# Start-up loading and splitting of the first weight chunk and first activation tiles, and the Vector engine's place for weight splits during the attention slots

A Trainium2 kernel in raw Bass, reviewed for correctness before it was run.

## The reference

~~~python
import math
import jax, jax.numpy as jnp
from jax import lax
import numpy as np
D_MODEL = 2048
BATCH = 1
SEQ = 256
DEPTH = 2
N_META = 16
GRID_W = 64
Q_BLOCK = 128
MIX_WIDTH = D_MODEL
BRANCH_W = MIX_WIDTH // 4
EPS = 1e-6
ROPE_THETA = 500000.0
AXIAL_THETA = 10000.0
A_V_DIM = 128
A_HEADS = BRANCH_W // A_V_DIM
A_QK_DIM = A_V_DIM // 2
A_ROT = A_QK_DIM // 4
B_HEAD_DIM = 128
B_HEADS = BRANCH_W // B_HEAD_DIM
B_KV_HEADS = B_HEADS // 2
C_V_DIM = 128
C_HEADS = BRANCH_W // C_V_DIM
C_NOPE = 128
C_ROPE = 64
C_Q_LORA = 3 * D_MODEL // 16
C_KV_LORA = D_MODEL // 8
POOL_WINDOWS = (2, 4, 8, 16)
D_GROUPS = len(POOL_WINDOWS)
D_GROUP_DIM = BRANCH_W // D_GROUPS
IN_SIZES = (
    A_HEADS * 2 * A_QK_DIM,
    A_HEADS * 2 * A_QK_DIM,
    A_HEADS * A_V_DIM,
    BRANCH_W,
    B_HEADS * B_HEAD_DIM,
    B_KV_HEADS * B_HEAD_DIM,
    B_KV_HEADS * B_HEAD_DIM,
    BRANCH_W,
    C_Q_LORA,
    C_KV_LORA,
    C_ROPE,
    BRANCH_W,
    BRANCH_W,
    BRANCH_W,
)
IN_COLS = sum(IN_SIZES)
kernel_name = 'hybrid_parallel_heads_encoder'
def rms_norm(x, w):
    x32 = x.astype(jnp.float32)
    y = x32 * lax.rsqrt(jnp.mean(x32 * x32, axis=-1, keepdims=True) + EPS)
    return (y * w.astype(jnp.float32)).astype(x.dtype)
def rope_table(pos, dim, theta):
    inv = theta ** (-jnp.arange(0, dim, 2, dtype=jnp.float32) / dim)
    ang = pos.astype(jnp.float32)[:, None] * inv[None, :]
    return jnp.cos(ang), jnp.sin(ang)
def apply_rope(x, cos, sin):
    half = x.shape[-1] // 2
    x1, x2 = x[..., :half], x[..., half:]
    c = cos.astype(x.dtype)
    s = sin.astype(x.dtype)
    return jnp.concatenate([x1 * c - x2 * s, x1 * s + x2 * c], axis=-1)
def softmax32(s, scale):
    return jax.nn.softmax(s.astype(jnp.float32) * scale, axis=-1)
def over_query_blocks(attend, qs):
    meta = tuple(q[:, :N_META] for q in qs)
    def to_blocks(q):
        b, l = q.shape[:2]
        n = (l - N_META) // Q_BLOCK
        return jnp.moveaxis(q[:, N_META:].reshape(b, n, Q_BLOCK, *q.shape[2:]), 1, 0)
    blocks = tuple(to_blocks(q) for q in qs)
    out = lax.map(lambda qb: attend(*qb), blocks)
    out = jnp.moveaxis(out, 0, 1)
    out = out.reshape(out.shape[0], -1, *out.shape[3:])
    return jnp.concatenate([attend(*meta), out], axis=1)
def diff_attention(q_raw, k_raw, v_raw, q_norm_w, k_norm_w, lam_params, subln_w, lambda_init, cos, sin):
    b, l = q_raw.shape[:2]
    q = rms_norm(q_raw.reshape(b, l, A_HEADS, 2, A_QK_DIM), q_norm_w)
    k = rms_norm(k_raw.reshape(b, l, A_HEADS, 2, A_QK_DIM), k_norm_w)
    c, s = cos[:, None, None, :], sin[:, None, None, :]
    q = jnp.concatenate([apply_rope(q[..., :A_ROT], c, s), q[..., A_ROT:]], axis=-1)
    k = jnp.concatenate([apply_rope(k[..., :A_ROT], c, s), k[..., A_ROT:]], axis=-1)
    v = v_raw.reshape(b, l, A_HEADS, A_V_DIM)
    lp = lam_params.astype(jnp.float32)
    lam = jnp.exp(jnp.sum(lp[0] * lp[1])) - jnp.exp(jnp.sum(lp[2] * lp[3])) + lambda_init
    scale = A_QK_DIM ** -0.5
    def attend(qb):
        p = softmax32(jnp.einsum('bqhmd,bkhmd->bhmqk', qb, k), scale)
        w = (p[:, :, 0] - lam * p[:, :, 1]).astype(v.dtype)
        return jnp.einsum('bhqk,bkhd->bqhd', w, v)
    o = over_query_blocks(attend, (q,))
    o = rms_norm(o, subln_w) * (1.0 - lambda_init)
    return o.reshape(b, l, BRANCH_W)
def axial_gqa(q_raw, k_raw, v_raw, q_norm_w, k_norm_w, cos_r, sin_r, cos_c, sin_c):
    b, l = q_raw.shape[:2]
    q = rms_norm(q_raw.reshape(b, l, B_HEADS, B_HEAD_DIM), q_norm_w)
    k = rms_norm(k_raw.reshape(b, l, B_KV_HEADS, B_HEAD_DIM), k_norm_w)
    v = v_raw.reshape(b, l, B_KV_HEADS, B_HEAD_DIM)
    half = B_HEAD_DIM // 2
    def axial(t):
        return jnp.concatenate([
            apply_rope(t[..., :half], cos_r[:, None, :], sin_r[:, None, :]),
            apply_rope(t[..., half:], cos_c[:, None, :], sin_c[:, None, :])], axis=-1)
    q, k = axial(q), axial(k)
    rep = B_HEADS // B_KV_HEADS
    scale = B_HEAD_DIM ** -0.5
    def attend(qb):
        bq, nq = qb.shape[:2]
        qg = qb.reshape(bq, nq, B_KV_HEADS, rep, B_HEAD_DIM)
        p = softmax32(jnp.einsum('bqgrd,bkgd->bgrqk', qg, k), scale).astype(v.dtype)
        return jnp.einsum('bgrqk,bkgd->bqgrd', p, v).reshape(bq, nq, BRANCH_W)
    return over_query_blocks(attend, (q,))
def latent_attention(cq_raw, ckv_raw, kr_raw, q_lat_w, kv_lat_w, w_uq, w_ukv, q_norm_w, k_norm_w, cos, sin):
    b, l = cq_raw.shape[:2]
    c_q = rms_norm(cq_raw, q_lat_w)
    c_kv = rms_norm(ckv_raw, kv_lat_w)
    q = jnp.einsum('blr,rn->bln', c_q, w_uq).reshape(b, l, C_HEADS, C_NOPE + C_ROPE)
    kv = jnp.einsum('blr,rn->bln', c_kv, w_ukv).reshape(b, l, C_HEADS, C_NOPE + C_V_DIM)
    q_nope = rms_norm(q[..., :C_NOPE], q_norm_w[:C_NOPE])
    q_rope = apply_rope(rms_norm(q[..., C_NOPE:], q_norm_w[C_NOPE:]), cos[:, None, :], sin[:, None, :])
    k_nope = rms_norm(kv[..., :C_NOPE], k_norm_w[:C_NOPE])
    v = kv[..., C_NOPE:]
    k_rope = apply_rope(rms_norm(kr_raw, k_norm_w[C_NOPE:]), cos, sin)
    scale = (C_NOPE + C_ROPE) ** -0.5
    def attend(qn, qr):
        s = (jnp.einsum('bqhd,bkhd->bhqk', qn, k_nope).astype(jnp.float32)
             + jnp.einsum('bqhd,bkd->bhqk', qr, k_rope).astype(jnp.float32))
        p = softmax32(s, scale).astype(v.dtype)
        return jnp.einsum('bhqk,bkhd->bqhd', p, v).reshape(qn.shape[0], qn.shape[1], BRANCH_W)
    return over_query_blocks(attend, (q_nope, q_rope))
def multiscale_pool(u, w_group, scale):
    b, l, _ = u.shape
    u32 = u.astype(jnp.float32)
    cs = jnp.concatenate([jnp.zeros((b, 1, BRANCH_W), jnp.float32), lax.cumsum(u32, axis=1)], axis=1)
    t = jnp.arange(l)
    outs = []
    for g, w in enumerate(POOL_WINDOWS):
        lo = jnp.clip(t - w // 2, 0, l)
        hi = jnp.clip(t + w - w // 2, 0, l)
        sl = slice(g * D_GROUP_DIM, (g + 1) * D_GROUP_DIM)
        csg = cs[..., sl]
        cnt = (hi - lo).astype(jnp.float32)[None, :, None]
        mean = (jnp.take(csg, hi, axis=1) - jnp.take(csg, lo, axis=1)) / cnt
        outs.append(mean - u32[..., sl])
    pooled = jnp.stack(outs, axis=2).astype(u.dtype)
    mixed = jnp.einsum('blgc,gcd->blgd', pooled, w_group).reshape(b, l, BRANCH_W)
    return mixed * scale
def hybrid_layer(x, norm_w, w_in, w_out, a_q_norm, a_k_norm, a_lambda, a_subln, b_q_norm, b_k_norm,
                 c_q_lat_norm, c_kv_lat_norm, c_w_uq, c_w_ukv, c_q_norm, c_k_norm, d_w_group, d_scale,
                 lambda_init, tabs):
    cos_a, sin_a, cos_r, sin_r, cos_c, sin_c, cos_m, sin_m = tabs
    h = rms_norm(x, norm_w)
    proj = jnp.einsum('bld,dn->bln', h, w_in)
    split_points = [int(v) for v in np.cumsum(IN_SIZES)[:-1]]
    (aq, ak, av, ag, bq, bk, bv, bg, cq, ckv, ckr, cg, du, dg) = jnp.split(proj, split_points, axis=-1)
    ya = diff_attention(aq, ak, av, a_q_norm, a_k_norm, a_lambda, a_subln, lambda_init, cos_a, sin_a)
    yb = axial_gqa(bq, bk, bv, b_q_norm, b_k_norm, cos_r, sin_r, cos_c, sin_c)
    yc = latent_attention(cq, ckv, ckr, c_q_lat_norm, c_kv_lat_norm, c_w_uq, c_w_ukv, c_q_norm, c_k_norm, cos_m, sin_m)
    yd = multiscale_pool(du, d_w_group, d_scale)
    y = jnp.concatenate([ya * jax.nn.silu(ag), yb * jax.nn.silu(bg),
                         yc * jax.nn.silu(cg), yd * jax.nn.silu(dg)], axis=-1)
    return x + jnp.einsum('bln,nd->bld', y, w_out)
def setup_inputs(seed: int = 0) -> dict:
    key = jax.random.key(seed)
    ks = jax.random.split(key, 24)
    f32 = jnp.float32
    def nrm(k, shape, scale):
        return jax.random.normal(k, shape, f32) * scale
    def gain(k, shape):
        return 1.0 + 0.02 * jax.random.normal(k, shape, f32)
    return {
        'x': nrm(ks[0], (BATCH, SEQ, D_MODEL), 1.0),
        'meta_tokens': nrm(ks[1], (N_META, D_MODEL), 1.0),
        'norm_w': gain(ks[2], (DEPTH, D_MODEL)),
        'w_in': nrm(ks[3], (DEPTH, D_MODEL, IN_COLS), D_MODEL ** -0.5),
        'w_out': nrm(ks[4], (DEPTH, MIX_WIDTH, D_MODEL), MIX_WIDTH ** -0.5),
        'a_q_norm': gain(ks[5], (DEPTH, A_QK_DIM)),
        'a_k_norm': gain(ks[6], (DEPTH, A_QK_DIM)),
        'a_lambda': nrm(ks[7], (DEPTH, 4, A_QK_DIM), 0.1),
        'a_subln': gain(ks[8], (DEPTH, A_V_DIM)),
        'b_q_norm': gain(ks[9], (DEPTH, B_HEAD_DIM)),
        'b_k_norm': gain(ks[10], (DEPTH, B_HEAD_DIM)),
        'c_q_lat_norm': gain(ks[11], (DEPTH, C_Q_LORA)),
        'c_kv_lat_norm': gain(ks[12], (DEPTH, C_KV_LORA)),
        'c_w_uq': nrm(ks[13], (DEPTH, C_Q_LORA, C_HEADS * (C_NOPE + C_ROPE)), C_Q_LORA ** -0.5),
        'c_w_ukv': nrm(ks[14], (DEPTH, C_KV_LORA, C_HEADS * (C_NOPE + C_V_DIM)), C_KV_LORA ** -0.5),
        'c_q_norm': gain(ks[15], (DEPTH, C_NOPE + C_ROPE)),
        'c_k_norm': gain(ks[16], (DEPTH, C_NOPE + C_ROPE)),
        'd_w_group': nrm(ks[17], (DEPTH, D_GROUPS, D_GROUP_DIM, D_GROUP_DIM), D_GROUP_DIM ** -0.5),
        'd_scale': gain(ks[18], (DEPTH, BRANCH_W)),
    }
def reference(x, meta_tokens, norm_w, w_in, w_out, a_q_norm, a_k_norm, a_lambda, a_subln, b_q_norm, b_k_norm,
              c_q_lat_norm, c_kv_lat_norm, c_w_uq, c_w_ukv, c_q_norm, c_k_norm, d_w_group, d_scale):
    b, n_tok, d = x.shape
    rows = n_tok // GRID_W
    l = N_META + n_tok
    h = jnp.concatenate([jnp.broadcast_to(meta_tokens[None].astype(x.dtype), (b, N_META, d)), x], axis=1)
    pos = jnp.arange(l, dtype=jnp.int32)
    cos_a, sin_a = rope_table(pos, A_ROT, ROPE_THETA)
    cos_m, sin_m = rope_table(pos, C_ROPE, ROPE_THETA)
    row_pos = jnp.concatenate([jnp.full((N_META,), -1, jnp.int32),
                               jnp.repeat(jnp.arange(rows, dtype=jnp.int32), GRID_W)])
    col_pos = jnp.concatenate([jnp.arange(N_META, dtype=jnp.int32),
                               jnp.tile(jnp.arange(GRID_W, dtype=jnp.int32), rows)])
    cos_r, sin_r = rope_table(row_pos, B_HEAD_DIM // 2, AXIAL_THETA)
    cos_c, sin_c = rope_table(col_pos, B_HEAD_DIM // 2, AXIAL_THETA)
    tabs = (cos_a, sin_a, cos_r, sin_r, cos_c, sin_c, cos_m, sin_m)
    for i in range(DEPTH):
        lambda_init = 0.8 - 0.6 * math.exp(-0.3 * i)
        h = hybrid_layer(h, norm_w[i], w_in[i], w_out[i], a_q_norm[i], a_k_norm[i], a_lambda[i], a_subln[i],
                         b_q_norm[i], b_k_norm[i], c_q_lat_norm[i], c_kv_lat_norm[i], c_w_uq[i], c_w_ukv[i],
                         c_q_norm[i], c_k_norm[i], d_w_group[i], d_scale[i], lambda_init, tabs)
    return h[:, N_META:]
_drawn_inputs = setup_inputs
def setup_inputs(seed=0):
    import zlib
    import numpy as np
    out = dict(_drawn_inputs(seed))
    spreads = {}
    factors = {'norm_w': 3.504,
     'a_q_norm': 8.0,
     'a_k_norm': 8.0,
     'a_subln': 30.103,
     'b_q_norm': 8.0,
     'b_k_norm': 8.0,
     'c_q_lat_norm': 8.0,
     'c_kv_lat_norm': 8.0,
     'c_q_norm': 8.0,
     'c_k_norm': 8.0,
     'd_scale': 8.0}
    for name, (base, spread) in spreads.items():
        noise = np.random.default_rng([zlib.crc32(name.encode()), seed]).standard_normal(out[name].shape)
        drawn = base * np.exp(spread * noise) if base else spread * noise
        out[name] = __import__('jax').numpy.asarray(drawn.astype(out[name].dtype))
    for name, factor in factors.items():
        out[name] = (out[name] * factor).astype(out[name].dtype)
    return out
~~~

## The kernel before

This version passed the check below.

Parts that the change does not touch are left out, as marked.

~~~python
import math
from contextlib import ExitStack
import numpy as np
from concourse import mybir
D_MODEL, SEQ, DEPTH, N_META, GRID_W = 2048, 256, 2, 16, 64
L = N_META + SEQ
EPS = 1e-6
KT = D_MODEL // 128
CK = 4
CHUNK = CK * 256
N_PAIRS = 23
O_PAIRS = D_MODEL // 256
U_CHUNKS = 5
LEAD_PAIRS = 4
SLOTS = 4 * N_PAIRS + U_CHUNKS + 4 * O_PAIRS
ENTRIES = (SLOTS + 1) // 2
RAW, RING, AHEAD = 3, 4, 3
WARM = 5
PAD = 16
OFF = dict(aq=0, ak=512, av=1024, ag=1536, bq=2048, bk=2560, bv=2816, bg=3072, cq=3584, ckv=3968,
           ckr=4224, cg=4288, du=4800, dg=5312)
PAIRS = [("cq", 0), ("ckv", 0), ("cqr", 2), ("cg", 0), ("cg", 2), ("du", 0), ("du", 2),
         ("aq", 0), ("ak", 0), ("av", 0), ("ag", 0), ("aq", 2), ("ak", 2), ("av", 2), ("ag", 2),
         ("bk", 0), ("bv", 0), ("bq", 0), ("bg", 0), ("bq", 2), ("bg", 2), ("dg", 0), ("dg", 2)]
PC = dict(norm=0, aq=16, ak=17, sub=18, bq=19, bk=21, cq=23, ckv=26, qn=28, qr=30, kn=31, kr=33, dsc=34,
          aq_turned=38, ak_turned=39, qr_turned=40, kr_turned=41)
N_PAR = 42
B_HEAD_AT = (0, 2, 1, 3)
PAIRED = ("bq", "bk", "qn", "kn")
N_MATS = 3 * 128
CC = dict(ident=0, ones=128, halves=256, edge=N_MATS,
          **{name: N_MATS + 64 + L * i
             for i, name in enumerate(("cos_a", "sin_a", "neg_b", "cos_b", "sin_b", "cos_c", "sin_c"))})
N_CONST = N_MATS + 64 + 7 * L
def lambda_init(layer):
    return 0.8 - 0.6 * math.exp(-0.3 * layer)
UP_TILES = (2, 2, 2, 4, 3)
def pair_slot(p):
    return 4 * p + (U_CHUNKS if p >= LEAD_PAIRS else 0)
def pair_end(layer, p):
    return 6 + p if layer == 0 and p < 2 else pair_slot(p) + 3
def out_end(n):
    return pair_slot(N_PAIRS) + (6 + n if n < 2 else 4 * n + 3)
# ... lines 44 to 48 left out
def summed_with(layer, i):
    tiles = query_tiles(layer)
    if tiles[-1][1] < 128 and i >= len(tiles) - 2:
        return len(tiles) - 2, len(tiles) - 1
    return i, i
OUT_ORDER = (0, 2, 1, 3)
FIRST_STEP = {("c", 0): (5, 3), ("c", 2): (7, 3), ("a", 0): (10, 2), ("a", 1): (12, 1), ("a", 2): (14, 1),
              ("a", 3): (16, 1), ("b", 0): (19, -1), ("b", 2): (21, 0)}
GATE_LATER = {("cg", 0): 5, ("cg", 1): 6, ("cg", 2): 0, ("cg", 3): 2, ("ag", 0): 0, ("ag", 1): 2, ("ag", 2): 2,
              ("ag", 3): 1, ("bg", 0): 0, ("bg", 1): 2, ("bg", 2): 0, ("bg", 3): 1, ("dg", 0): 0, ("dg", 1): 2,
              ("dg", 2): 0, ("dg", 3): 1}
def score_steps(layer):
    n = len(query_tiles(layer))
    first = {key: pair_slot(p) + more for key, (p, more) in FIRST_STEP.items()}
    return [(s0 + 2 * i, b, h, i) for (b, h), s0 in first.items() for i in range(n)]
AT_TENSOR = dict(chunk=0.5, score=0.515, lat_stat=0.595, xsum=0.6, rope_stat=0.6, sub_stat=0.6, mix=0.605, pv=0.61,
                 p_turn=0.863, v_turn=1.817)
AT_SCALAR = dict(rope_fin=-0.166, lat_fin=0.07, mix_out=0.09, lat_pre=0.097, sub_fin=0.1, rope_pre=0.11,
                 y_split=0.66, xscale=0.283, sub_pre=0.439, x_out=0.55, p_out=0.56, gate=0.65, s_exp=0.579,
                 lift=0.6, up_out=0.705, up_next=0.715, split=0.71, x_square=0.72, y_gate=0.73, y_lat=0.74, lam_exp=0.793, v_out=1.297)
AT_VECTOR = dict(sq_sum=0.2, rope_mid=0.25, rope_turn=0.65, s_max=-0.418, lam_dot=-0.35, sub_fin=-0.345, rope_fin=-0.34, lat_fin=0.055, head_out=0.17,
                 y_split=0.75, pool=0.266, xscale=0.283, gate=0.7, s_scale=0.491, x_out=0.512, rescale=0.55,
                 x_add=0.614, split=0.71, lam_out=0.82, y_gate=0.76, y_lat=0.72)
MOVED = {**{("lift", l, 3, 0): -0.55 for l in range(DEPTH)}, **{("split", l, 18): -0.98 for l in range(DEPTH)},
         ("split", 1, 56): 0.54, ("lift", 1, 2, 1): 0.49, ("lift", 0, 22, 0): -0.39, ("split", 1, 102): 0.87,
         ("rescale", 0, 20, 1): 1.01, ("split", 1, 101): 0.95}
def make_plan(at_engine):
    plan = []
    def at(slot, stage):
        kind = {"gate": "y_gate", "lat_fin": "y_lat"}.get(stage[1], "y_split") if stage[0] == "y_split" else stage[0]
        if kind in at_engine:
            plan.append((slot + at_engine[kind] + MOVED.get(stage, 0), len(plan), stage))
    for n in (0, 1):
        plan += [(-11, 2 * n, ("split_half", n)), (-11, 2 * n + 1, ("x_half", n))]
    for n in (0, 1):
        plan.append((-8 + n, 0, ("second_half", n)))
    for s in range(2, AHEAD + 1):
        plan.append((-10 + 2 * s, 0, ("split", 0, s)))
    plan += [(-5, 0, ("x_first", 0, 1)), (-3, 0, ("x_first", 0, 2)), (2.9, 0, ("x_first", 0, 3))]
    for g in range(DEPTH * SLOTS):
        at(g, ("chunk", *divmod(g, SLOTS)))
        if AHEAD < g + AHEAD < DEPTH * SLOTS:
            at(g, ("split", *divmod(g + AHEAD, SLOTS)))
    for l in range(DEPTH):
        g0 = l * SLOTS
        if l == 0:
            for c in range(4):
                at(c + 5, ("x_square", l, c))
            for n in range(3):
                at(n + 7, ("x_add", l, n))
            for n, stage in enumerate(("lam_dot", "lam_exp", "lam_out")):
                at(10 + n, (stage, l))
        at(g0 + (2 if l else 10), ("xsum", l))
        at(g0 + (3 if l else 11), ("xscale", l))
        for p, (kind, i0) in enumerate(PAIRS):
            end = g0 + pair_end(l, p)
            for j in (0, 1):
                at(end, ("lift", l, p, j))
                at(end if l else max(11, end), ("rescale", l, p, j))
                s = end + 1 + j
# ... lines 109 to 132 left out
        s = g0 + pair_slot(3)
        for n, key in enumerate(("cq", "ckv")):
            at(s + n, ("lat_pre", l, key))
            at(s + n, ("sq_sum", "lat", l, key))
# ... lines 137 to 143 left out
        for c in range(U_CHUNKS):
            for j in range(UP_TILES[c]):
                at(s + 4 + c, ("up_next" if c < 3 and j else "up_out", l, c, j))
        posts = [("qn", 0), ("kn", 0), ("qr", 0), ("qr", 1), ("qn", 1), ("kn", 1)]
        for n, (key, i) in enumerate(posts):
            s = g0 + pair_slot(4) + 1 + n + (2 if i else 0)
            at(s, ("rope_pre", l, key, i, None))
# ... lines 151 to 188 left out
def build(nc, xt, w_stream, params, lam_rows, consts, out):
    F32, F32R = mybir.dt.float32, mybir.dt.float32r
    ALU, ACT, AX = mybir.AluOpType, mybir.ActivationFunctionType, mybir.AxisListType
    ctx = ExitStack()
    def sb(name, shape, dt=F32):
        return ctx.enter_context(nc.sbuf_tensor(name, shape, dt))
    def bank(name):
        return ctx.enter_context(nc.psum_tensor(name, [128, 512], F32))
    def sem(name):
        return ctx.enter_context(nc.semaphore(name))
# ... lines 199 to 244 left out
    LATENT = {"cq": (0, 3), "ckv": (3, 2)}
    SCALE = {"a": 64 ** -0.5, "b": 128 ** -0.5, "c": 192 ** -0.5}
# ... lines 247 to 250 left out
    def v_columns(head):
        c = 256 * (head % 2) + 128 * (head // 2)
        return slice(c, c + 128)
    def square_store(c):
        return (q_st, k_st, g_st)[c][:, :, :] if c < 3 else probs[:, :, :, :].rearrange("p a b t -> p (a b) t")
    def place_in_p_t(l, i):
        first = summed_with(l, i)[0]
        return sum(nq for _, nq in query_tiles(l)[first:i])
    def summed_tile(l, i):
        first, last = summed_with(l, i)
        return query_tiles(l)[first][0], sum(nq for _, nq in query_tiles(l)[first:last + 1])
    def pair_view(t, n):
        w = max(n, 128)
        return t[:, 0:2 * w].rearrange("p (m q) -> p m q", m=2)[:, :, 0:n]
    s_const, s_par, s_lam, s_dw = sem("s_const"), sem("s_par"), sem("s_lam"), sem("s_dw")
    s_x = [sem(f"s_x{i}") for i in range(4)]
    s_first = [sem(f"s_first{i}") for i in range(4)]
    s_half, s_x_half = sem("s_half"), sem("s_x_half")
    half_hi, half_lo, warm_zero = sem("half_hi"), sem("half_lo"), sem("warm_zero")
    second_hi, second_lo = sem("second_hi"), sem("second_lo")
    s_tab = sem("s_tab")
    s_raw = [sem(f"s_raw{i}") for i in range(RAW)]
    s_stored = sem("s_stored")
    hi_ready, lo_ready, chunk_done = sem("hi_ready"), sem("lo_ready"), sem("chunk_done")
    tile_done = sem("tile_done")
    lifted = sem("lifted")
    scaled = sem("scaled")
    up_taken = sem("up_taken")
    xt_taken = sem("xt_taken")
    sq_x = sem("sq_x")
    h_hi_ready, h_ready = sem("h_hi_ready"), sem("h_ready")
    acc_ready = sem("acc_ready")
    pre_done, stat_done, rn_ready, fin_done = sem("pre_done"), sem("stat_done"), sem("rn_ready"), sem("fin_done")
    turned_v, v_ready = sem("turned_v"), sem("v_ready")
# ... lines 285 to 290 left out
    act_own, dve_own = sem("act_own"), sem("dve_own")
    lam_ready, lam_exp = sem("lam_ready"), sem("lam_exp")
    tails_zero = sem("tails_zero")
    summed, rotated = sem("summed"), sem("rotated")
# ... lines 295 to 299 left out
    def chunk_size(s):
        kind, a, _ = chunk_kind(0, s)
        return 768 if kind == "up" and a < 3 else CHUNK
    def chunk_kind(l, s):
        if l == 0 and s < 8:
            return "in", s % 2, s // 2
        u0 = pair_slot(3) + 4
# ... lines 307 to 319 left out
    for l in range(DEPTH):
        for s in range(SLOTS):
# ... lines 322 to 328 left out
            for m in members:
                n_taken[m[0]] += 1
                tile_no[(l, *m)] = n_tile
                if m[0] == "out" and m[1] == 1:
                    side[n_tile] = (l, m[2])
                if l == 0 and m[0] == "in" and m[1] == 1:
# ... lines 335 to 464 left out
    o_before, n_o, sums_before = [], 0, [0]
    for k, (l, n, _, b, h, i) in enumerate(steps):
        o_before.append(n_o)
        done = i == summed_with(l, i)[1]
        n_o += 1 if done and (b != "a" or i == len(query_tiles(l)) - 1) else 0
        sums_before.append(sums_before[-1] + done)
    def needs_of(branch, h):
        return {"a": [("aq", h), ("ak", h)],
# ... lines 473 to 503 left out
                    tile_sem[(l, kind, a, j)] = (tile_done, n_mid)
                else:
                    tile_sem[(l, kind, a, j)] = (chunk_done, g)
    def bank_of(tile):
        if tile in side:
            l, j = side[tile]
            return (t_ps, o_ps)[j] if l is None else (norm_ps, swap_ps)[j]
        return dense[tile % 2]
    def wait_tile(eng, l, kind, a, j):
        which, n = tile_sem[(l, kind, a, j)]
        eng.wait_ge(which, n)
        return bank_of(tile_no[(l, kind, a, j)])
    block = ctx.enter_context(nc.Block())
    @block.sync
    def _(sp):
        for n in (0, 1):
            at = slice(CHUNK // 2 * n, CHUNK // 2 * n + CHUNK // 2)
            sp.dma_start(raw[:, 0, at], w_stream[0, :, at]).then_inc(s_first[0] if n else s_half, 16)
            sp.dma_start(x[:, 2 * n:2 * n + 2, :], xt[:, 2 * n:2 * n + 2, :]).then_inc(s_x[0] if n else s_x_half, 16)
        for c in range(1, 4):
            at = slice(CHUNK * (c % 2), CHUNK * (c % 2) + CHUNK)
            sp.dma_start(raw[:, c // 2, at], w_stream[c // 2, :, at]).then_inc(s_first[c], 16)
            if c != 2:
                q = (c + 1) // 2
                sp.dma_start(x[:, 4 * q:4 * q + 4, :], xt[:, 4 * q:4 * q + 4, :]).then_inc(s_x[q], 16)
        for e in range(2, DEPTH * ENTRIES):
            if e >= RAW:
                l, n = divmod(e - RAW, ENTRIES)
                s_last = 2 * n + 1 - (1 if 2 * n + 1 >= u_end else 0)
                if 2 * n + 1 == u_end:
                    s_last = u_end - 1
                sp.wait_ge(lo_ready, l * SLOTS + s_last + 1)
            if e % ENTRIES == 0 and e:
                l = e // ENTRIES
                sp.wait_ge(mixed_ps, 4 * l)
                sp.dma_start(d_w[:, :], consts[:, N_CONST + 512 * l:N_CONST + 512 * l + 512]).then_inc(s_dw, 16)
            sp.dma_start(raw[:, e % RAW, :], w_stream[e, :, :]).then_inc(s_raw[e % RAW], 16)
            if e == 2:
                sp.dma_start(x[:, 12:16, :], xt[:, 12:16, :]).then_inc(s_x[3], 16)
            if e == 5:
                sp.dma_start(lam_in, lam_rows).then_inc(s_lam, 16)
                sp.dma_start(con[:, 0:N_MATS], consts[:, 0:N_MATS]).then_inc(s_const, 16)
            if e == 6:
                sp.dma_start(con[:, N_MATS:N_CONST], consts[:, N_MATS:N_CONST]).then_inc(s_tab, 16)
                sp.dma_start(d_w[:, :], consts[:, N_CONST:N_CONST + 512]).then_inc(s_dw, 16)
        q0 = first_query(DEPTH - 1)
        for n in range(O_PAIRS):
            sp.wait_ge(xt_taken, 2 * O_PAIRS * (DEPTH - 1) + 2 * n + 2)
            sp.dma_start(out[:, 2 * n:2 * n + 2, :], x[:, 2 * n:2 * n + 2, q0:L]).then_inc(s_stored, 16)
        sp.wait_ge(s_stored, 16 * O_PAIRS)
    @block.tensor
    def _(pe):
        def warm_up(_):
            pe.wait_ge(warm_zero, 1)
            for _ in range(WARM):
                nc.tensor.matmul(s_ps[0][:, 0:L], g_st[:, 0, 0:128], g_st[:, 1, :], start=True, stop=True)
# ... lines 560 to 563 left out
        def bank_for(tile):
            if tile in side:
                l, j = side[tile]
                if l is None:
                    pass
                elif j == 0:
# ... lines 570 to 578 left out
        def chunk(l, s):
            kind, a, b = chunk_kind(l, s)
            g = l * SLOTS + s
            hi, lo = w_hi[:, g % RING, :], w_lo[:, g % RING, :]
            if g == 0:
                first_chunk(hi, lo).then_inc(chunk_done, 1)
                return
            pe.wait_ge(*((second_lo, 1) if g == 1 else (lo_ready, g + 1)))
            if kind == "up":
                mm = up_chunk(l, a, hi, lo)
            else:
                xhi, xlo = (h_hi, h_lo) if kind == "in" else (y_hi, y_lo)
                for j in (0, 1):
                    t0 = tile_from(l, PAIRS[a][0], j) if kind == "in" else first_query(l)
                    tile = tile_no[(l, kind, a, j)]
                    ps = bank_for(tile) if b == 0 else bank_of(tile)
                    for k in range(CK):
                        kt = CK * (OUT_ORDER[b] if kind == "out" else b) + k
                        if a == 0 and j == 0 and kind == "in":
                            pe.wait_ge(h_ready, KT * l + kt + 1)
                        if a == 0 and j == 0 and kind == "out":
                            if OUT_ORDER[b] == 3:
                                pe.wait_ge(y_ready, y_count[(l, 3, k)])
                            elif k == 0:
                                pe.wait_ge(y_ready, y_count[(l, OUT_ORDER[b])])
                        if g == 1 and j == 0 and k == CK // 2:
                            pe.wait_ge(lo_ready, 2)
                        c = 256 * k + 128 * j
                        mm = three(ps[:, 0:L - t0], hi[:, c:c + 128], lo[:, c:c + 128],
                                   xhi[:, kt, t0:L], xlo[:, kt, t0:L], b + k == 0, (b, k) == (3, CK - 1))
                    if b == 3 and j == 0:
                        mm.then_inc(tile_done, 1)
            mm.then_inc(chunk_done, 1)
        def first_chunk(hi, lo):
            for k in range(CK):
                if k == 0:
                    pe.wait_ge(half_lo, 1)
                if k == CK // 2:
                    pe.wait_ge(lo_ready, 1)
                pe.wait_ge(h_ready, k + 1)
                for j in (0, 1):
                    c = 256 * k + 128 * j
                    mm = three(dense[j][:, 0:L], hi[:, c:c + 128], lo[:, c:c + 128],
                               h_hi[:, k, :], h_lo[:, k, :], k == 0, False)
            return mm
        def up_chunk(l, c, hi, lo):
            if c == 0:
                pe.wait_ge(y_ready, y_count[(l, "cq")])
            if c == 3:
                pe.wait_ge(y_ready, y_count[(l, "ckv")])
            q0 = first_query(l)
            for j in range(up_tiles(c)):
                ps = bank_for(tile_no[(l, "up", c, j)])
                if c < 3:
                    for k in range(3):
                        w = slice(256 * k + 128 * j, 256 * k + 128 * j + 128)
                        mm = three(ps[:, 0:L - q0], hi[:, w], lo[:, w],
                                   y_hi[:, k, q0:L], y_lo[:, k, q0:L], k == 0, k == 2)
                elif c == 3:
                    for k in range(2):
                        w = slice(512 * k + 128 * j, 512 * k + 128 * j + 128)
                        mm = three(ps[:, 0:L], hi[:, w], lo[:, w],
                                   y_hi[:, 3 + k, :], y_lo[:, 3 + k, :], k == 0, k == 1)
                else:
                    for odd in (0, 1):
                        n = 128 if j < 2 else (16, 32)[odd]
                        t = long_blocks(odd)[j] if j < 2 else (256, -16)[odd]
                        for k in range(2):
                            yhi, ylo = (y[:, 2 + k:4 + k, :].rearrange("p k t -> p (k t)")[:, L + t:L + t + n]
                                        for y in (y_hi, y_lo))
                            w = slice(512 * k + 256 * odd, 512 * k + 256 * odd + 256)
                            mm = three(ps[0:n, 256 * odd:256 * odd + 256], yhi, ylo, hi[:, w], lo[:, w],
                                       k == 0, k == 1)
# ... lines 652 to 697 left out
        def score(l, n):
# ... lines 699 to 710 left out
            if branch == "c":
                parts.append((c_st[:, 6 + h // 2, :], c_st[:, 5, :]))
            for n_part, (queries, keys) in enumerate(parts):
                for m in (0, 1):
                    half = slice(64 * m, 64 * m + 64)
                    mm = nc.tensor.matmul(s_ps[m][0:nq, 0:L], queries[half, q:q + nq], keys[half, :],
                                          start=n_part == 0, stop=n_part == len(parts) - 1)
            mm.then_inc(scores_ready, 1)
        def p_turn(l, n):
# ... lines 720 to 723 left out
            if k:
                pe.wait_ge(pt_ready, k)
            for at_m, m in enumerate((h % 2,) if branch == "a" else (0, 1)):
                for b, t in enumerate(long_blocks(m)):
                    c = 256 * at_m + 128 * b
                    nc.tensor.transpose(t_ps[:, c:c + nq], probs[0:nq, k % 2, m, t:t + 128], ident[0:nq, 0:nq])
            if branch != "a" and o_before[k]:
                pe.wait_ge(o_taken, o_before[k])
            tails = probs[0:nq, k % 2, :, :].rearrange("p m t -> p (m t)")[:, 256:288]
# ... lines 733 to 751 left out
        def sub_stat(l, n):
# ... lines 753 to 755 left out
            nc.tensor.matmul(norm_ps[:, t0:L], ones, sq[:, 2 * parity("sub_stat", l, n), t0:L],
                             start=True, stop=True).then_inc(stat_done, 1)
        run = dict(setup=warm_up, chunk=chunk, xsum=xsum, rope_stat=rope_stat, lat_stat=lat_stat, v_turn=v_turn, mix=mix,
                   score=score, p_turn=p_turn, pv=pv, sub_stat=sub_stat)
        for stage, *what in tensor_plan:
            if stage in run:
                run[stage](*what)
    @block.scalar
    def _(act):
        own = [0]
        def link(ins):
            own[0] += 1
            ins.then_inc(act_own, 1)
            act.wait_ge(act_own, own[0])
        def signal(ins, which, n):
            ins.then_inc(which, 1)
            act.wait_ge(which, n)
        def setup(_):
            act.dma_start(par[:, :], params).then_inc(s_par, 16)
            nc.scalar.preload_act_table_set("natural_log_exp_and_others")
        def split_half(n):
            at = slice(CHUNK // 2 * n, CHUNK // 2 * n + CHUNK // 2)
            act.wait_ge((s_half, s_first[0])[n], 16)
            signal(nc.scalar.activation(w_hi[:, 0, at], raw[:, 0, at], ACT.Copy), (half_hi, hi_ready)[n], 1)
        def second_half(n):
            at, of = (slice(a + CHUNK // 2 * n, a + CHUNK // 2 * n + CHUNK // 2) for a in (0, CHUNK))
            if n == 0:
                act.wait_ge(s_first[1], 16)
            signal(nc.scalar.activation(w_hi[:, 1, at], raw[:, 0, of], ACT.Copy), (second_hi, hi_ready)[n], 1 + n)
        def x_half(n):
            if n == 0:
                act.wait_ge(s_par, 16)
            act.wait_ge((s_x_half, s_x[0])[n], 16)
            for kt in (2 * n, 2 * n + 1):
                x_hi(0, kt)
        def x_first(_, c):
            act.wait_ge(s_x[c], 16)
            for kt in range(4 * c, 4 * c + 4):
                x_hi(0, kt)
        def x_square(l, c):
            signal(nc.scalar.activation(square_store(c), x[:, 4 * c:4 * c + 4, :], ACT.Square), sq_x, c + 1)
        def lambda_exp(_):
            act.wait_ge(lam_ready, 1)
            act.wait_ge(tails_zero, 1)
            signal(nc.scalar.activation(lam_sum[:, :], lam_sum[:, :], ACT.Exp), lam_exp, 1)
        def x_tile(l, kt):
            n = KT * (l - 1) + kt
            act.wait_ge(acc_ready, max(1, n))
            signal(nc.scalar.activation(sq[:, kt % 2, :], x[:, kt, :], ACT.Square), sq_x, 4 + n + 1)
            x_hi(l, kt)
        def x_hi(l, kt):
            signal(nc.scalar.activation(h_hi[:, kt, :], x[:, kt, :], ACT.Copy, scale=pcol(l, "norm", kt)),
                   h_hi_ready, KT * l + kt + 1)
        def x_out(l, n):
            if l < DEPTH - 1:
                for kt in (2 * n, 2 * n + 1):
                    act.wait_ge(xt_taken, KT * l + kt + 1)
                    x_tile(l + 1, kt)
        def split(l, s):
            g = l * SLOTS + s
            e, half = entry(l, s)
            n = chunk_size(s)
            if e < 2:
                act.wait_ge(s_first[s], 16)
            else:
                act.wait_ge(s_raw[e % RAW], 16 * (e // RAW + (e % RAW > 1)))
            if g >= RING:
                act.wait_ge(chunk_done, g - RING + 1)
            signal(nc.scalar.activation(w_hi[:, g % RING, 0:n], raw[:, e % RAW, CHUNK * half:CHUNK * half + n],
                                        ACT.Copy), hi_ready, g + 1)
        def lift(l, p, j):
            kind, i0 = PAIRS[p]
            ps = wait_tile(act, l, "in", p, j)
            if not uses_row(kind):
                if l:
                    act.wait_ge(y_ready, max(y_count[(l - 1, 3, i)] for i in range(4)))
                if kind == "cqr" and j and l:
                    act.wait_ge(scores_ready, last_step_using(l - 1, "c", "k", 3))
            else:
                prev = previous_row(l, p)
                if prev:
# ... lines 837 to 846 left out
                    elif pk[1] == "g":
                        act.wait_ge(gate_done, gate_no[("gate", prev[0], pk, i, j)])
            signal(nc.scalar.activation(tile_place(l, p, j), ps[:, 0:L - tile_from(l, kind, j)], ACT.Copy), lifted,
                   scaled_no[(l, p, j)])
        def up_out(l, c, j):
# ... lines 852 to 927 left out
        def y_split(*source):
# ... lines 929 to 933 left out
            elif l:
                act.wait_ge(chunk_done, SLOTS * l)
            signal(nc.scalar.activation(out_(y_hi), src, ACT.Copy), y_hi_done, n)
        def gate(l, kind, i, j):
            t0 = gate_from(l)
# ... lines 939 to 947 left out
        def v_out(l, kind, i):
# ... lines 949 to 953 left out
            link(nc.scalar.activation(v_st[:, 0:2, c], swap_ps[:, 0:256].rearrange("p (b d) -> p b d", b=2),
                                      ACT.Copy))
            signal(nc.scalar.activation(v_st[0:32, 2, c], swap_ps[0:32, 256:384], ACT.Copy), v_ready,
                   v_no[(l, kind, i)])
        def mix_out(l, g):
            n = 4 * l + g + 1
            act.wait_ge(mixed_ps, n)
            act.wait_ge(y_ready, y_count[(l, "ckv")])
            signal(nc.scalar.activation(c_st[:, g, :], swap_ps[:, 0:L], ACT.Copy, scale=pcol(l, "dsc", g)), mixed, n)
        def s_exp(l, n):
            k = step_no[(l, n)]
# ... lines 965 to 970 left out
                signal(nc.scalar.activation(probs[0:nq, k % 2, m, :], s_ps[m][0:nq, 0:L], ACT.Exp,
                                            bias=stat[0:nq, 2 + m:3 + m], scale=SCALE[b],
                                            accum_out=stat[0:nq, 4 + m:5 + m]), exp_done, 2 * k + m + 1)
        def p_out(l, n):
            k = step_no[(l, n)]
            _, b, h, i = score_steps(l)[n]
            nq = query_tiles(l)[i][1]
            at_q = place_in_p_t(l, i)
            act.wait_ge(turned_p, k + 1)
            if sums_before[k]:
                act.wait_ge(pv_done, sums_before[k])
            n = 2 if b == "a" else 4
            link(nc.scalar.activation(p_t[:, 0:n, at_q:at_q + nq],
                                      t_ps[:, 0:128 * n].rearrange("p (b q) -> p b q", b=n)[:, :, 0:nq], ACT.Copy))
            signal(nc.scalar.activation(p_t[0:32, 4, at_q:at_q + nq], turned_tails(b, nq), ACT.Copy), pt_ready, k + 1)
        run = dict(setup=setup, split_half=split_half, second_half=second_half, x_half=x_half, lift=lift, x_first=x_first, x_square=x_square, lam_exp=lambda_exp,
                   x_out=x_out, split=split,
                   up_out=up_out, up_next=up_out, rope_pre=rope_pre,
                   lat_pre=lat_pre, sub_pre=sub_pre, xscale=xscale, rope_fin=rope_fin, lat_fin=lat_fin,
                   sub_fin=sub_fin, y_split=y_split, gate=gate, v_out=v_out, mix_out=mix_out, s_exp=s_exp,
                   p_out=p_out)
        for stage, *what in scalar_plan:
            if stage in run:
                run[stage](*what)
    @block.vector
    def _(dve):
        own = [0]
        def link(ins):
            own[0] += 1
            ins.then_inc(dve_own, 1)
            dve.wait_ge(dve_own, own[0])
        def signal(ins, which, n):
            ins.then_inc(which, 1)
            dve.wait_ge(which, n)
        def setup(_):
            nc.vector.memset(g_st[:, 0:2, :], 0.0).then_inc(warm_zero, 1)
            link(nc.vector.memset(eps_c[:, :], EPS))
            link(nc.vector.memset(one_c[:, :], 1.0))
            link(nc.vector.memset(row[:, :, :], 0.0))
            link(nc.vector.memset(v_st[:, 2, :], 0.0))
            link(nc.vector.memset(p_t[:, 4, :], 0.0))
            link(nc.vector.memset(odd_only[:, :], 1.0))
            nc.vector.memset(odd_only[0:16, :], 0.0).then_inc(tails_zero, 1)
        def split_half(n):
            at = slice(CHUNK // 2 * n, CHUNK // 2 * n + CHUNK // 2)
            dve.wait_ge((half_hi, hi_ready)[n], 1)
            signal(nc.vector.tensor_tensor(w_lo[:, 0, at], raw[:, 0, at], w_hi[:, 0, at].bitcast(F32), ALU.subtract),
                   (half_lo, lo_ready)[n], 1)
        def second_half(n):
            at, of = (slice(a + CHUNK // 2 * n, a + CHUNK // 2 * n + CHUNK // 2) for a in (0, CHUNK))
            dve.wait_ge((second_hi, hi_ready)[n], 1 + n)
            signal(nc.vector.tensor_tensor(w_lo[:, 1, at], raw[:, 0, of], w_hi[:, 1, at].bitcast(F32), ALU.subtract),
                   (second_lo, lo_ready)[n], 1 + n)
        def x_half(n):
            if n == 0:
                dve.wait_ge(s_par, 16)
            dve.wait_ge((s_x_half, s_x[0])[n], 16)
            for kt in (2 * n, 2 * n + 1):
                x_lo(0, kt)
        def x_first(_, c):
            dve.wait_ge(s_x[c], 16)
            for kt in range(4 * c, 4 * c + 4):
                x_lo(0, kt)
        def x_add(l, n):
            a = square_store(0)
            dve.wait_ge(sq_x, n + 2)
            link(nc.vector.tensor_tensor(a, a, square_store(n + 1), ALU.add))
            if n < 2:
                return
            link(nc.vector.tensor_tensor(a[:, 0:2, :], a[:, 0:2, :], a[:, 2:4, :], ALU.add))
            signal(nc.vector.tensor_tensor(acc[:, :], a[:, 0, :], a[:, 1, :], ALU.add), acc_ready, 1)
        def lam_dot(_):
            dve.wait_ge(s_lam, 16)
            for l in range(DEPTH):
                v = lam_in.rearrange("p (l a b d) -> p l a b d", l=DEPTH, a=2, b=2)
                for a in (0, 1):
                    link(nc.vector.tensor_tensor(ta[:, 0:64], v[:, l, a, 0, :], v[:, l, a, 1, :], ALU.mult))
                    link(nc.vector.reduce_sum(lam_sum[:, 2 * l + a:2 * l + a + 1], ta[:, 0:64], AX.X))
            signal(nc.vector.memset(stat[:, :], 0.0), lam_ready, 1)
        def lam_out(_):
            dve.wait_ge(lam_exp, 1)
            for l in range(DEPTH):
                li = lambda_init(l)
                c = slice(l, l + 1)
                link(nc.vector.tensor_tensor(neg_lam[:, c], lam_sum[:, 2 * l + 1:2 * l + 2],
                                             lam_sum[:, 2 * l:2 * l + 1], ALU.subtract))
# ... lines 1057 to 1074 left out
        def x_out(l, n):
# ... lines 1076 to 1081 left out
            if l < DEPTH - 1:
                for kt in (2 * n, 2 * n + 1):
                    x_tile(l + 1, kt)
        def split(l, s):
            g = l * SLOTS + s
            e, half = entry(l, s)
            n = chunk_size(s)
            dve.wait_ge(hi_ready, g + 1)
            signal(nc.vector.tensor_tensor(w_lo[:, g % RING, 0:n], raw[:, e % RAW, CHUNK * half:CHUNK * half + n],
                                           w_hi[:, g % RING, 0:n].bitcast(F32), ALU.subtract), lo_ready, g + 1)
        def rescale(l, p, j):
            dve.wait_ge(lifted, scaled_no[(l, p, j)])
# ... lines 1094 to 1222 left out
        def s_max(l, n):
# ... lines 1224 to 1229 left out
            signal(nc.vector.tensor_scalar(stat[0:nq, 2:4], stat[0:nq, 0:2], -SCALE[b], None, ALU.mult),
                   bias_ready, k + 1)
        def s_scale(l, n):
            k = step_no[(l, n)]
            _, b, h, i = score_steps(l)[n]
            nq = query_tiles(l)[i][1]
            dve.wait_ge(exp_done, 2 * k + 2)
            link(nc.vector.reciprocal(stat[0:nq, 6:8], stat[0:nq, 4:6]))
            p = [probs[0:nq, k % 2, m, :] for m in (0, 1)]
            if b == "a":
                link(nc.vector.tensor_tensor(stat[0:nq, 7:8], stat[0:nq, 7:8], neg_lam[0:nq, l:l + 1], ALU.mult))
                link(nc.vector.tensor_scalar(p[1], p[1], stat[0:nq, 7:8], None, ALU.mult))
                last = nc.vector.scalar_tensor_tensor(p[h % 2], p[0], stat[0:nq, 6:7], p[1], ALU.mult, ALU.add)
            else:
                link(nc.vector.tensor_scalar(p[0], p[0], stat[0:nq, 6:7], None, ALU.mult))
                last = nc.vector.tensor_scalar(p[1], p[1], stat[0:nq, 7:8], None, ALU.mult)
            signal(last, w_ready, k + 1)
        run = dict(setup=setup, split_half=split_half, second_half=second_half, x_half=x_half, x_first=x_first, x_add=x_add, lam_dot=lam_dot, lam_out=lam_out,
                   x_out=x_out, split=split, rescale=rescale, sq_sum=sq_sum, rope_mid=rope_mid, rope_turn=rope_turn, rope_fin=rope_fin,
                   lat_fin=lat_fin, sub_fin=sub_fin, head_out=head_out, y_split=y_split, gate=gate, pool=pool,
                   s_max=s_max, s_scale=s_scale)
        waited = [False]
        for stage, *what in vector_plan:
            if stage in ("rope_mid", "rope_turn", "rope_fin") and not waited[0]:
                dve.wait_ge(s_tab, 16)
                waited[0] = True
            if stage in run:
                run[stage](*what)
    ctx.close()
C_TURN = [16 * h + 32 * t + d for h in (0, 1) for t in (0, 1) for d in range(16)]
def constants():
    def table(pos, dim, theta):
        inv = np.float32(theta) ** (-np.arange(0, dim, 2, dtype=np.float32) / np.float32(dim))
# ... lines 1263 to 1277 left out
    cols = np.concatenate([np.arange(N_META), np.tile(np.arange(GRID_W), SEQ // GRID_W)])
# ... lines 1279 to 1295 left out
B_HALVES = [list(range(a, a + 32)) + list(range(a + 64, a + 96)) for a in (0, 32)]
def pack_weights(w_in, w_out, uq, ukv):
    stream = np.zeros((DEPTH * ENTRIES, 128, 2, CHUNK), w_in.dtype)
    for l in range(DEPTH):
        wi = w_in[l].reshape(KT, 128, -1)
        wo = w_out[l].reshape(KT, 128, -1)[[0, 1, 2, 3] + [4 + h for h in B_HEAD_AT] + list(range(8, KT))]
        n = l * 2 * ENTRIES
        def add(block):
# ... lines 1304 to 1306 left out
            n += 1
        for b in range(KT // CK) if l == 0 else ():
            for p in (0, 1):
                a = OFF[PAIRS[p][0]]
# ... lines 1311 to 1365 left out
def kernel(**inputs):
# ... lines 1367 to 1379 left out
    args = [nc.dram_tensor(f"{n}_dram", a.shape, mybir.dt.from_np(a.dtype), kind="ExternalInput").ap()
            for n, a in arrays.items()]
    out = nc.dram_tensor("out_dram", (128, KT, SEQ), mybir.dt.float32, kind="ExternalOutput").ap()
# ... lines 1383 to 1387 left out
~~~

## The change

The first matmuls should start sooner. The first weight chunk now arrives and is split into high and low parts in three pieces of 1, 1 and 2 k-tiles instead of two halves, and the first four activation tiles are fetched from the Scalar queue in matching pieces, so they no longer queue behind weights on the sync queue. The next activation tiles are also converted two at a time, earlier in the plan. During the slots where attention runs, the Vector engine performs each weight split just after the softmax scaling instead of before it, so that the scaling, which the transposes wait for, is not held up.

~~~diff
--- before.py
+++ after.py
@@ -16,8 +16,9 @@
 ENTRIES = (SLOTS + 1) // 2
 RAW, RING, AHEAD = 3, 4, 3
 WARM = 5
 PAD = 16
+FIRST = [(0, 1), (1, 2), (2, 4)]
 OFF = dict(aq=0, ak=512, av=1024, ag=1536, bq=2048, bk=2560, bv=2816, bg=3072, cq=3584, ckv=3968,
            ckr=4224, cg=4288, du=4800, dg=5312)
 PAIRS = [("cq", 0), ("ckv", 0), ("cqr", 2), ("cg", 0), ("cg", 2), ("du", 0), ("du", 2),
          ("aq", 0), ("ak", 0), ("av", 0), ("ag", 0), ("aq", 2), ("ak", 2), ("av", 2), ("ag", 2),
@@ -71,21 +72,26 @@
                  x_add=0.614, split=0.71, lam_out=0.82, y_gate=0.76, y_lat=0.72)
 MOVED = {**{("lift", l, 3, 0): -0.55 for l in range(DEPTH)}, **{("split", l, 18): -0.98 for l in range(DEPTH)},
          ("split", 1, 56): 0.54, ("lift", 1, 2, 1): 0.49, ("lift", 0, 22, 0): -0.39, ("split", 1, 102): 0.87,
          ("rescale", 0, 20, 1): 1.01, ("split", 1, 101): 0.95}
+LATE_SPLITS = (27, 95)
 def make_plan(at_engine):
     plan = []
     def at(slot, stage):
         kind = {"gate": "y_gate", "lat_fin": "y_lat"}.get(stage[1], "y_split") if stage[0] == "y_split" else stage[0]
         if kind in at_engine:
-            plan.append((slot + at_engine[kind] + MOVED.get(stage, 0), len(plan), stage))
-    for n in (0, 1):
-        plan += [(-11, 2 * n, ("split_half", n)), (-11, 2 * n + 1, ("x_half", n))]
+            place = at_engine[kind] + MOVED.get(stage, 0)
+            if kind == "split" and at_engine is AT_VECTOR and LATE_SPLITS[0] <= stage[2] < LATE_SPLITS[1]:
+                place = 1 + at_engine["s_scale"] + 0.03
+            plan.append((slot + place, len(plan), stage))
+    for n in range(len(FIRST)):
+        plan += [(-11, 2 * n, ("split_part", n)), (-11, 2 * n + 1, ("x_part", n))]
     for n in (0, 1):
         plan.append((-8 + n, 0, ("second_half", n)))
     for s in range(2, AHEAD + 1):
         plan.append((-10 + 2 * s, 0, ("split", 0, s)))
-    plan += [(-5, 0, ("x_first", 0, 1)), (-3, 0, ("x_first", 0, 2)), (2.9, 0, ("x_first", 0, 3))]
+    plan += [(-6.5, 0, ("x_first", 4, 6)), (-5, 0, ("x_first", 6, 8)), (-3, 0, ("x_first", 8, 12)),
+             (2.9, 0, ("x_first", 12, 16))]
     for g in range(DEPTH * SLOTS):
         at(g, ("chunk", *divmod(g, SLOTS)))
         if AHEAD < g + AHEAD < DEPTH * SLOTS:
             at(g, ("split", *divmod(g + AHEAD, SLOTS)))
@@ -264,10 +270,10 @@
         return t[:, 0:2 * w].rearrange("p (m q) -> p m q", m=2)[:, :, 0:n]
     s_const, s_par, s_lam, s_dw = sem("s_const"), sem("s_par"), sem("s_lam"), sem("s_dw")
     s_x = [sem(f"s_x{i}") for i in range(4)]
     s_first = [sem(f"s_first{i}") for i in range(4)]
-    s_half, s_x_half = sem("s_half"), sem("s_x_half")
-    half_hi, half_lo, warm_zero = sem("half_hi"), sem("half_lo"), sem("warm_zero")
+    s_part, s_x_part = [sem("s_part0"), sem("s_part1")], [sem("s_x_part0"), sem("s_x_part1")]
+    part_hi, part_lo, warm_zero = sem("part_hi"), sem("part_lo"), sem("warm_zero")
     second_hi, second_lo = sem("second_hi"), sem("second_lo")
     s_tab = sem("s_tab")
     s_raw = [sem(f"s_raw{i}") for i in range(RAW)]
     s_stored = sem("s_stored")
@@ -515,12 +521,11 @@
         return bank_of(tile_no[(l, kind, a, j)])
     block = ctx.enter_context(nc.Block())
     @block.sync
     def _(sp):
-        for n in (0, 1):
-            at = slice(CHUNK // 2 * n, CHUNK // 2 * n + CHUNK // 2)
-            sp.dma_start(raw[:, 0, at], w_stream[0, :, at]).then_inc(s_first[0] if n else s_half, 16)
-            sp.dma_start(x[:, 2 * n:2 * n + 2, :], xt[:, 2 * n:2 * n + 2, :]).then_inc(s_x[0] if n else s_x_half, 16)
+        for n, (a, b) in enumerate(FIRST):
+            at = slice(256 * a, 256 * b)
+            sp.dma_start(raw[:, 0, at], w_stream[0, :, at]).then_inc((*s_part, s_first[0])[n], 16)
         for c in range(1, 4):
             at = slice(CHUNK * (c % 2), CHUNK * (c % 2) + CHUNK)
             sp.dma_start(raw[:, c // 2, at], w_stream[c // 2, :, at]).then_inc(s_first[c], 16)
             if c != 2:
@@ -610,11 +615,11 @@
                         mm.then_inc(tile_done, 1)
             mm.then_inc(chunk_done, 1)
         def first_chunk(hi, lo):
             for k in range(CK):
-                if k == 0:
-                    pe.wait_ge(half_lo, 1)
-                if k == CK // 2:
+                if k < 2:
+                    pe.wait_ge(part_lo, k + 1)
+                if k == 2:
                     pe.wait_ge(lo_ready, 1)
                 pe.wait_ge(h_ready, k + 1)
                 for j in (0, 1):
                     c = 256 * k + 128 * j
@@ -770,28 +775,32 @@
         def signal(ins, which, n):
             ins.then_inc(which, 1)
             act.wait_ge(which, n)
         def setup(_):
+            act.dma_start(x[:, 0:1, :], xt[:, 0:1, :]).then_inc(s_x_part[0], 16)
             act.dma_start(par[:, :], params).then_inc(s_par, 16)
+            act.dma_start(x[:, 1:2, :], xt[:, 1:2, :]).then_inc(s_x_part[1], 16)
+            act.dma_start(x[:, 2:4, :], xt[:, 2:4, :]).then_inc(s_x[0], 16)
             nc.scalar.preload_act_table_set("natural_log_exp_and_others")
-        def split_half(n):
-            at = slice(CHUNK // 2 * n, CHUNK // 2 * n + CHUNK // 2)
-            act.wait_ge((s_half, s_first[0])[n], 16)
-            signal(nc.scalar.activation(w_hi[:, 0, at], raw[:, 0, at], ACT.Copy), (half_hi, hi_ready)[n], 1)
+        def split_part(n):
+            at = slice(256 * FIRST[n][0], 256 * FIRST[n][1])
+            act.wait_ge((*s_part, s_first[0])[n], 16)
+            signal(nc.scalar.activation(w_hi[:, 0, at], raw[:, 0, at], ACT.Copy), part_hi if n < 2 else hi_ready,
+                   (1, 2, 1)[n])
         def second_half(n):
             at, of = (slice(a + CHUNK // 2 * n, a + CHUNK // 2 * n + CHUNK // 2) for a in (0, CHUNK))
             if n == 0:
                 act.wait_ge(s_first[1], 16)
             signal(nc.scalar.activation(w_hi[:, 1, at], raw[:, 0, of], ACT.Copy), (second_hi, hi_ready)[n], 1 + n)
-        def x_half(n):
+        def x_part(n):
             if n == 0:
                 act.wait_ge(s_par, 16)
-            act.wait_ge((s_x_half, s_x[0])[n], 16)
-            for kt in (2 * n, 2 * n + 1):
+            act.wait_ge((*s_x_part, s_x[0])[n], 16)
+            for kt in range(*FIRST[n]):
                 x_hi(0, kt)
-        def x_first(_, c):
-            act.wait_ge(s_x[c], 16)
-            for kt in range(4 * c, 4 * c + 4):
+        def x_first(a, b):
+            act.wait_ge(s_x[a // 4], 16)
+            for kt in range(a, b):
                 x_hi(0, kt)
         def x_square(l, c):
             signal(nc.scalar.activation(square_store(c), x[:, 4 * c:4 * c + 4, :], ACT.Square), sq_x, c + 1)
         def lambda_exp(_):
@@ -982,9 +991,9 @@
             n = 2 if b == "a" else 4
             link(nc.scalar.activation(p_t[:, 0:n, at_q:at_q + nq],
                                       t_ps[:, 0:128 * n].rearrange("p (b q) -> p b q", b=n)[:, :, 0:nq], ACT.Copy))
             signal(nc.scalar.activation(p_t[0:32, 4, at_q:at_q + nq], turned_tails(b, nq), ACT.Copy), pt_ready, k + 1)
-        run = dict(setup=setup, split_half=split_half, second_half=second_half, x_half=x_half, lift=lift, x_first=x_first, x_square=x_square, lam_exp=lambda_exp,
+        run = dict(setup=setup, split_part=split_part, second_half=second_half, x_part=x_part, lift=lift, x_first=x_first, x_square=x_square, lam_exp=lambda_exp,
                    x_out=x_out, split=split,
                    up_out=up_out, up_next=up_out, rope_pre=rope_pre,
                    lat_pre=lat_pre, sub_pre=sub_pre, xscale=xscale, rope_fin=rope_fin, lat_fin=lat_fin,
                    sub_fin=sub_fin, y_split=y_split, gate=gate, v_out=v_out, mix_out=mix_out, s_exp=s_exp,
@@ -1010,27 +1019,27 @@
             link(nc.vector.memset(v_st[:, 2, :], 0.0))
             link(nc.vector.memset(p_t[:, 4, :], 0.0))
             link(nc.vector.memset(odd_only[:, :], 1.0))
             nc.vector.memset(odd_only[0:16, :], 0.0).then_inc(tails_zero, 1)
-        def split_half(n):
-            at = slice(CHUNK // 2 * n, CHUNK // 2 * n + CHUNK // 2)
-            dve.wait_ge((half_hi, hi_ready)[n], 1)
+        def split_part(n):
+            at = slice(256 * FIRST[n][0], 256 * FIRST[n][1])
+            dve.wait_ge(part_hi if n < 2 else hi_ready, (1, 2, 1)[n])
             signal(nc.vector.tensor_tensor(w_lo[:, 0, at], raw[:, 0, at], w_hi[:, 0, at].bitcast(F32), ALU.subtract),
-                   (half_lo, lo_ready)[n], 1)
+                   part_lo if n < 2 else lo_ready, (1, 2, 1)[n])
         def second_half(n):
             at, of = (slice(a + CHUNK // 2 * n, a + CHUNK // 2 * n + CHUNK // 2) for a in (0, CHUNK))
             dve.wait_ge((second_hi, hi_ready)[n], 1 + n)
             signal(nc.vector.tensor_tensor(w_lo[:, 1, at], raw[:, 0, of], w_hi[:, 1, at].bitcast(F32), ALU.subtract),
                    (second_lo, lo_ready)[n], 1 + n)
-        def x_half(n):
+        def x_part(n):
             if n == 0:
                 dve.wait_ge(s_par, 16)
-            dve.wait_ge((s_x_half, s_x[0])[n], 16)
-            for kt in (2 * n, 2 * n + 1):
+            dve.wait_ge((*s_x_part, s_x[0])[n], 16)
+            for kt in range(*FIRST[n]):
                 x_lo(0, kt)
-        def x_first(_, c):
-            dve.wait_ge(s_x[c], 16)
-            for kt in range(4 * c, 4 * c + 4):
+        def x_first(a, b):
+            dve.wait_ge(s_x[a // 4], 16)
+            for kt in range(a, b):
                 x_lo(0, kt)
         def x_add(l, n):
             a = square_store(0)
             dve.wait_ge(sq_x, n + 2)
@@ -1243,9 +1252,9 @@
             else:
                 link(nc.vector.tensor_scalar(p[0], p[0], stat[0:nq, 6:7], None, ALU.mult))
                 last = nc.vector.tensor_scalar(p[1], p[1], stat[0:nq, 7:8], None, ALU.mult)
             signal(last, w_ready, k + 1)
-        run = dict(setup=setup, split_half=split_half, second_half=second_half, x_half=x_half, x_first=x_first, x_add=x_add, lam_dot=lam_dot, lam_out=lam_out,
+        run = dict(setup=setup, split_part=split_part, second_half=second_half, x_part=x_part, x_first=x_first, x_add=x_add, lam_dot=lam_dot, lam_out=lam_out,
                    x_out=x_out, split=split, rescale=rescale, sq_sum=sq_sum, rope_mid=rope_mid, rope_turn=rope_turn, rope_fin=rope_fin,
                    lat_fin=lat_fin, sub_fin=sub_fin, head_out=head_out, y_split=y_split, gate=gate, pool=pool,
                    s_max=s_max, s_scale=s_scale)
         waited = [False]
~~~

## The check

The check is the build for the chip, then a run in the instruction-level simulator with its race detector on. The run must end, and the outputs must be finite and agree with the reference within bounds. The ways it can end:

A. it passes
B. a data race: two accesses to the same memory (SBUF, PSUM or DRAM) that nothing orders, a PSUM bank conflict among them
C. a semaphore race: a wait that different increments can meet, or an increment or clear that is not ordered with a wait and can change what the wait sees
D. deadlock or hang: instructions wait on each other for ever, whether the build finds the cycle, the simulator stops, or the run times out
E. NaN or inf turns up in an output or on the way
F. wrong values: finite, but they differ from the reference by more than the check allows
G. a read of memory that was never written or still holds another tile's data, or an access out of bounds
H. the build refuses the kernel: no space, an operand or instruction that the hardware rules do not allow, or a check of the builder such as low-precision accumulation
I. the chip stops the program with an error

## The review, before the run

**Order of risk.** The start-up pieces can be checked fully against the shown code. The moved Vector splits touch orderings that partly lie in omitted lines, so they carry the most risk.

**First weight chunk.**
- `FIRST` gives columns 0:256, 256:512 and 512:1024 of `raw[:, 0]`. These are disjoint and cover the 1024-column chunk.
- Each DMA has its own semaphore (`s_part[0]`, `s_part[1]`, `s_first[0]`) and one increment of 16, so no two transfers share a count.
- Scalar raises `part_hi` to 1 and 2, then `hi_ready` to 1. Vector waits for exactly those values and raises `part_lo` to 1 and 2, then `lo_ready` to 1.
- `second_half` still takes `hi_ready` and `lo_ready` to 2, so `split(0, 2)` finds 3 next.
- In `first_chunk`, k=0 reads columns 0:256 after `part_lo` 1. k=1 reads 256:512 after 2. k=2 and 3 read 512:1024 after `lo_ready` 1. The pieces match.
- The sync queue reuses `raw` slot 0 at e=3, after `lo_ready` 2. Vector reaches that only after all three pieces and both second halves.

**First activation tiles.**
- Tiles 0, 1 and 2:4 are now loaded in Scalar's `setup` with separate semaphores. The sync queue keeps 4:8, 8:12 and 12:16. Every tile is loaded once.
- Both engines wait `(*s_x_part, s_x[0])[n]`, and the parameter wait stays at n == 0.
- The x_part ranges are 0, 1 and 2–3. The later `x_first` ranges are 4–5, 6–7, 8–11 and 12–15, with `s_x[a // 4]` giving 1, 1, 2, 3.
- `h_hi_ready` is therefore raised in order 1..16, as `x_hi` expects.
- Sort keys at -11 run 0..5 and alternate split and x. `x_first` at -6.5 falls between `second_half` 1 and split 2 on both engines. No cyclic wait arises.
- `x_square` on Scalar follows its own waits for all four tiles of each group.

**Late splits: own order.**
- The Vector split of chunk c moves from c-2.29 to c-1.479 for slots 27..94. The tensor chunk is at c+0.5, still almost two slots later.
- At the boundaries, split 26 is at 23.71 and 27 at 25.521; split 94 is at 92.521 and 95 at 92.71. `lo_ready` stays in order.
- The override drops `MOVED` for ("split", 1, 56) on Vector only. Scalar runs it at 54.25 and Vector at 54.521, in sequence.

**Late splits: buffers.**
- `w_lo` is overwritten only after `hi_ready` g+1. Scalar raises that after `chunk_done` g-RING+1, so the tensor reads are finished.
- `raw` is refilled only after `lo_ready`, so a later split merely holds the DMA back.

**Late splits: deadlock.**
- Scalar's split of c is at c-2.29. Its raw entry needs at most Vector's split c-5, now at c-6.479.
- Its ring slot needs chunk c-4, whose split is at c-5.479.
- `s_scale` now runs ahead of the split and waits for `exp_done`. The exponentials rest on scores whose preceding chunks were split slots earlier.
- Visible engine offsets differ by under half a slot where a consumer is planned ahead of its producer, against about two slots of slack.

**Least trust.** Vector work such as `y_split`, `rope_mid`, `head_out`, `pool` and `s_scale` can now precede a `hi_ready` wait it used to follow. If any of it relied on that wait to order a reuse against Scalar, a race would open. The visible paths carry their own waits: `exp_done` in `s_scale`, `lifted` in `rescale`. Separate semaphores are declared for the statistics, summing and rotation. Waits on `lo_ready` by the tensor and sync engines only become stronger. Several of these bodies are omitted, so the suspicion is reduced but not fully closed.

**Numerics and build.** The arithmetic and PSUM use are unchanged. Two more semaphores are declared. Each new DMA row is at least 1024 bytes.

A 83%, B 8%, C 2%, D 4%, E 0.5%, F 1%, G 0.5%, H 0.7%, I 0.3%.

Forecast: A.

## The result

The version passed the check. It also gave the right result on a Trainium2 chip.

## Why

**First weight chunk.** `FIRST` cuts the 1024 columns of `raw[:, 0]` into 0:256, 256:512 and 512:1024. Each piece has its own transfer semaphore, `(*s_part, s_first[0])[n]`, which one transfer raises by 16.

Scalar raises `part_hi` to 1 and 2, then `hi_ready` to 1. Vector waits for those values and raises `part_lo` to 1 and 2, then `lo_ready` to 1. The tensor engine follows the same cut: `if k < 2: pe.wait_ge(part_lo, k + 1)` and `if k == 2: pe.wait_ge(lo_ready, 1)`. Each k-tile is 256 columns wide, so every matmul reads columns already split.

Keeping the old `if k == 0` would have left k=1 without a wait of its own on the second piece. `pe.wait_ge(h_ready, k + 1)` would probably still have held it back, since Vector runs `x_part` 1 after `split_part` 1 and `x_lo` appears to raise `h_ready`, but the body of `x_lo` is in omitted lines.

**Counts shared with the ordinary splits.** Only the last piece raises `hi_ready` and `lo_ready`, and `second_half` takes them to 2. Chunk 2 then waits for `hi_ready` 3. Raising these semaphores for every piece would have let later waits of the form `g + 1` pass early. The sync queue refills `raw` slot 0 at e=3 after `lo_ready` 2, which Vector reaches after all its start-up pieces in program order.

**Activation tiles.** Scalar's `setup` loads tiles 0, 1 and 2:4, and the sync queue loads 4:8, 8:12 and 12:16. Tile ranges and semaphores agree: `s_x[a // 4]` gives 1, 1, 2, 3 for starts 4, 6, 8, 12. The transfers now come from two queues, and no order between them is assumed. The Trainium skill, "DMA: Bandwidth & Descriptors", says only the full 16 means all data has landed. Both engines wait for 16 on a semaphore of that transfer alone.

**Order of Vector's splits.** The split of chunk c stands in slot c-3. Its place goes from 0.71 to 1.521 for chunks 27 to 94 of each layer, so it sits at c-1.479 rather than c-2.29. At the entry, 26 is at 23.71 and 27 at 25.521. At the exit, 94 is at 92.521 and 95 at 92.71, a margin of 0.189.

A place above 1.71 would have put 95 ahead of 94 on Vector. In layer 0 the wait inside `signal` for 95 would then need `lo_ready` 96 with only 95 possible. Vector would wait for a split that stands behind it in its own stream.

**Late splits and buffers.** Vector writes `w_lo` after `dve.wait_ge(hi_ready, g + 1)`. Scalar raises that count after `act.wait_ge(chunk_done, g - RING + 1)`, so the tensor engine has finished with the ring slot. A refill of `raw` waits for `lo_ready`; a late split only delays it.

**Late splits and progress.** In tensor order a chunk at c+0.5 stands just ahead of a score at c+0.515. That chunk needs Vector's split at c-1.479. A `s_scale` that depends on this score should stand no earlier than about c+0.491 on Vector, behind the split by about two slots or more.

**Not settled.** The slots given to the attention stages, the bodies of several Vector stages and the calls of `make_plan` are in omitted lines. In the check's run no race or hang was found in a Vector stage that used to follow the earlier `hi_ready` wait, but no line shown proves it for each. No version with one part left out was run, and no timing is shown.

## On a chip

This version also gave the right result on a Trainium2 chip; whether another timing of the start-up transfers would matter was not run. The Trainium skill, "DMA: Bandwidth & Descriptors", says transfers from different queues share the same 16 engines and have no order among them, and the shown code relies on none because each piece has its own semaphore awaited at 16. Whether the matmuls start sooner rests on nothing shown.

## The review in hindsight

The review chose A, and that was right. The step that decided it was the arithmetic at the edges of the moved range: "split 94 is at 92.521 and 95 at 92.71. `lo_ready` stays in order." Together with the match of pieces in `first_chunk` and the buffer waits, this closed the visible ways to a race or a hang.

One step was thinner than it reads: "Visible engine offsets differ by under half a slot where a consumer is planned ahead of its producer". The offsets in the `AT_` tables count only after the slot of each stage is added, and most attention slots are in omitted lines. The firmer argument was the one just before it: a chunk's split stands about two slots ahead of the chunk, and the score comes behind the chunk on the tensor engine.

The doubt about Vector stages that used to follow the `hi_ready` wait was a fair one and was left open openly. The pass answers it without showing which lines carry the order.

## What to carry to other kernels

When a stage that raises a running count is moved for a range of trips only, compute its place against its neighbour at both ends of the range, since a swap there can make an engine wait for its own later work. When one transfer is cut into pieces, check that writer, splitter and reader use the same cut, that each piece in flight that is waited for by itself has its own semaphore awaited in full, and that only the last piece raises the count later trips share. When a wait moves later in an engine's stream, check that the work now ahead of it does not depend on it.
